# A change to a kernel

A Trainium2 kernel in raw Bass. Each change is traced through the code before it is run; then its result is given, and at the end why.

## The inputs

From the reference program:

~~~python
D_MODEL = 1024
BATCH = 1
SEQ = 1024
DEPTH = 2
GRID_W = 64
HEAD_DIM = 64
N_HEADS_A = D_MODEL // (2 * HEAD_DIM)
N_HEADS_B = D_MODEL // (4 * HEAD_DIM)
N_GROUPS_C = D_MODEL // (4 * HEAD_DIM)
WIDTH_A = N_HEADS_A * HEAD_DIM
WIDTH_B = N_HEADS_B * HEAD_DIM
WIDTH_C = N_GROUPS_C * HEAD_DIM
MIX_WIDTH = WIDTH_A + WIDTH_B + WIDTH_C
N_HEADS_TOTAL = MIX_WIDTH // HEAD_DIM
IN_WIDTH = 3 * WIDTH_A + 2 * WIDTH_B + WIDTH_C
NA_ROWS_MAX = 8
NA_COLS = 16
CHUNK = 128
D_FF = -(-8 * D_MODEL // (3 * 256)) * 256
EPS = 1e-6
NEG_INF = -1e9
kernel_name = "hybrid_natten_gmlp_fnet_encoder"
_drawn_inputs = setup_inputs
def setup_inputs(seed: int = 0) -> dict:
    key = jax.random.key(seed)
    ks = jax.random.split(key, 16)
    f32 = jnp.float32
    nrm = lambda k, shp, sc: jax.random.normal(k, shp, f32) * sc
    return {
        "x": jax.random.normal(ks[0], (BATCH, SEQ, D_MODEL), f32),
        "norm_mix_g": 1.0 + nrm(ks[1], (DEPTH, D_MODEL), 0.05),
        "w_in": nrm(ks[2], (DEPTH, D_MODEL, IN_WIDTH), D_MODEL ** -0.5),
        "rpb": nrm(ks[3], (DEPTH, N_HEADS_A, 2 * NA_ROWS_MAX - 1, 2 * NA_COLS - 1), 0.5),
        "gmlp_ln_g": 1.0 + nrm(ks[4], (DEPTH, WIDTH_B), 0.05),
        "gmlp_ln_b": nrm(ks[5], (DEPTH, WIDTH_B), 0.02),
        "w_spatial": nrm(ks[6], (DEPTH, N_HEADS_B, CHUNK, CHUNK), CHUNK ** -0.5),
        "b_spatial": 1.0 + nrm(ks[7], (DEPTH, N_HEADS_B, CHUNK), 0.1),
        "head_norm_g": 1.0 + nrm(ks[8], (DEPTH, MIX_WIDTH), 0.05),
        "w_out": nrm(ks[9], (DEPTH, MIX_WIDTH, D_MODEL), MIX_WIDTH ** -0.5),
        "norm_ffn_g": 1.0 + nrm(ks[10], (DEPTH, D_MODEL), 0.05),
        "w_gate": nrm(ks[11], (DEPTH, D_MODEL, D_FF), D_MODEL ** -0.5),
        "w_up": nrm(ks[12], (DEPTH, D_MODEL, D_FF), D_MODEL ** -0.5),
        "w_down": nrm(ks[13], (DEPTH, D_FF, D_MODEL), D_FF ** -0.5),
        "final_norm_g": 1.0 + nrm(ks[14], (D_MODEL,), 0.05),
    }
def setup_inputs(seed=0):
    import zlib
    import numpy as np
    out = dict(_drawn_inputs(seed))
    spreads = {}
    factors = {'gmlp_ln_g': 3.389, 'gmlp_ln_b': 7.662}
    for name, (base, spread) in spreads.items():
        noise = np.random.default_rng([zlib.crc32(name.encode()), seed]).standard_normal(out[name].shape)
        drawn = base * np.exp(spread * noise) if base else spread * noise
        out[name] = __import__('jax').numpy.asarray(drawn.astype(out[name].dtype))
    for name, factor in factors.items():
        out[name] = (out[name] * factor).astype(out[name].dtype)
    return out
~~~

## The kernel

This version passes the check below. Parts that the changes do not touch are left out, as marked.

~~~python
from contextlib import ExitStack
import numpy as np
import concourse.bass as bass
from concourse import mybir
F32 = mybir.dt.float32
F32R = mybir.dt.float32r
F16 = mybir.dt.float16
ALU = mybir.AluOpType
ACT = mybir.ActivationFunctionType
AX_X = mybir.AxisListType.X
P = 128
D, S, DEPTH = 1024, 1024, 2
KT_D = D // P
HALF = 512
DH = 64
CW = 2 * (DH + 1)
QUARTER = 256
HA = D // (2 * DH)
HB = D // (4 * DH)
WA, WB = HA * DH, HB * DH
IN_W = 3 * WA + 2 * WB + WB
FF = -(-8 * D // (3 * 256)) * 256
FT = FF // P
NI = FT // 2
EPS = 1e-6
GW = 64
GROWS = S // GW
KH, KW = 8, 16
QR, QC = 8, 16
KR, KC = 12, 32
NKEY = KR * KC
NJ = GW // QC
COMBO = [0, 1, 1, 2]
BAND = [min(max(QC * j - KW // 2, 0), GW - KC) for j in range(NJ)]
NEG = -1e9
TILES = [(0, 0), (0, 1), (1, 0), (1, 1), (2, 1), (2, 0), (3, 0), (3, 1)]
BIAS_BUF = [0, 1, 0, 1, 1, 0, 1, 0]
BIAS_NTH = [1, 1, 2, 2, 2, 2, 3, 3]
BIAS_GROUP = [3 * rr + COMBO[j] for j, rr in TILES]
NP = 4
ALL_SLOT = ([2, 5, 0, 1, 2, 0, 1, 2, 0, 1, 2, 6, 0, 1, 8, 9, 0, 10] + [7, 6, 10, 1, 4, 5, 11, 0]
            + [1, 2, 0, 1, 2, 0, 1, 2])
OUT_P, OUT_M, PIECES = 18, 26, 34
GROUPS = ("xc", "z", "v", "q", "k")
FIRST_P = (0, 2, 6, 10, 14, OUT_P)
COLUMN = dict(q=0, k=512, v=1024, z=1536, xc=2048)
SLOTS = 12
SPLIT_ORDER = [0, 1, 2, 3, 4, 5, 6, 7, 8, 14, 15, 9, 10, 12, 11, 13, 17, 16] + list(range(18, PIECES))
USED_ORDER = [0, 2, 3, 6, 7, 10, 11, 14, 15] + list(range(18, 25))
PER_SLOT = [sum(s == t for t in ALL_SLOT) for s in range(SLOTS)]
def nth_in_slot(p):
    return sum(t == ALL_SLOT[p] for t in ALL_SLOT[:p])
BANKS = [4, 5, 6, 7, 0, 1, 2, 3]
OUT_ORDER = [4, 5, 6, 7, 0, 1, 2, 3]
FFT_STEPS = 13
K_MAJOR = [(k, h) for k in range(KT_D) for h in range(2)]
LAST_FIRST = [(k, 1) for k in range(KT_D)] + [(k, 0) for k in range(KT_D)]
X_ORDER = [K_MAJOR, LAST_FIRST, LAST_FIRST]
PRODUCTS = (1, 2, 5, 6, 3, 7, 4)
OPERAND = ("b11", "b21", "t1", "t2", "b22", "t3", "t4")
DOWN_PRODUCTS = (1, 5, 6, 3, 7, 2, 4)
DOWN_OPERAND = ("b11", "t1", "t2", "b22", "t3", "b21", "t4")
SUM_NTH = {5: 0, 6: 1, 3: 2, 7: 3}
GU_STEPS, DN_STEPS = 14 * NI, 7 * NI
STEPS = GU_STEPS + DN_STEPS
LEAD, W_RING, T_RING, LAST = 4, 5, 7, 4
SUMS = 12 * NI
EVENTS = ("c11g", "c11u", "m11", "u2g", "u4g", "u2u", "u4u", "c12g", "c12u", "m12", "u3g", "c22g", "t1",
          "u3u", "c22u", "m22", "c21g", "t2", "t3", "c21u", "m21", "t4")
PER_PAIR = len(EVENTS)
EVENT_STEP = (2, 3, 3, 6, 6, 7, 7, 8, 9, 9, 10, 10, 10, 11, 11, 11, 12, 12, 12, 13, 13, 13)
FRONT = 4
ORDER = ([(p, j) for p in range(FRONT) for j in range(4)] + [(p, j) for p in range(FRONT) for j in range(4, 14)]
         + [(p, j) for p in range(FRONT, NI) for j in range(14)])
AT_STEP = {pj: q for q, pj in enumerate(ORDER)}
EVENT_NTH = {pe: n for n, pe in enumerate((p, e) for p, j in ORDER for e, k in zip(EVENTS, EVENT_STEP) if k == j)}
SILU_STEP = {"m11": 2, "m12": 8, "m22": 10, "m21": 12}
SILU_NTH = {pe: n for n, pe in enumerate((p, e) for p, j in ORDER for e, k in SILU_STEP.items() if k == j)}
RAW_ORDER = ([("b11", k) for k in range(4)] + [("b21", k) for k in range(4)]
# ... lines 80 to 82 left out
RAWS = len(RAW_ORDER)
X_ADDS = 44
def x_final(k, h):
    return (20, 28)[k >= 4] + k % 4 + 1 if h else (36, 40)[k >= 4] + k % 4 + 1
def summed(order, i):
    h = order[i][1]
    second = [j for j, (_, hh) in enumerate(order) if hh == h][1]
    last = max(i, second)
    return sum(order[j] != next(o for o in order if o[1] == order[j][1]) for j in range(last + 1))
KB = 1024
BASE = 16512
AT = dict(
    X=0, HH=32, HL=64,
    QH=96, KH=112, QL=128, KL=32, RAW=64, SQ=120,
    TW=96, EO=112, Z=120, T=128, AB=128, SQB=128,
    VN=96, UV=144, XC=160, VB0=152, VB1=160,
    ACC=192, RM=196, BIAS0=176, BIAS1=188, L=168, OT=174,
    ACC_FFN=196, WD=32, U=136,
)
SLOT_AT = [168, 176, 184, 192, 128, 136, 152, 144, 112, 120, 188, 160]
SQ_FFN_AT = [192, 194, 198]
OPERAND_AT = dict(t1=32, t2=48, b22=64, t3=80, b11=96, b21=112, t4=128)
GU_RAW_AT = [[144, 148], [152, 156]]
W_RING_AT = [160, 164, 168, 172, 176]
T_RING_AT = [144, 152, 180, 148, 156, 128, 132]
EARLY_AT = {1: 48, 2: 64}
EARLY_LAST_AT = 64
HIDDEN_AT = dict(ag2=180, au2=182, g11=184, g12=186, g22=188, g21=190, x0=192, x1=194, ag=196, au=198)
def build(nc, x, win, wout, wom, wg, wu, wd, bias, wsp, bsp, lng, lnb, gmix, ghead, gffn, gfin,
          tw, bd, ident, out):
    ctx = ExitStack()
    with ctx:
        def at(name, kb, shape, dt=F32):
            return nc.alloc_sbuf_tensor_at(name, shape, dt, offset=BASE + int(kb * KB))
        X = at("x_res", AT["X"], [P, KT_D, S])
        HH = at("h_hi", AT["HH"], [P, KT_D, S], F32R)
        HL = at("h_lo", AT["HL"], [P, KT_D, S], F32R)
        QH = at("q_hi", AT["QH"], [P, NP, S], F32R)
        QL = at("q_lo", AT["QL"], [P, NP, S], F32R)
        QR_ = at("q_raw", AT["QL"], [P, NP, S])
        SQA = at("att_sq", AT["QH"], [P, NP, S])
        KH_ = at("k_hi", AT["KH"], [P, NP, S], F32R)
        KL = at("k_lo", AT["KL"], [P, NP, S], F32R)
        KR_ = at("k_raw", AT["KL"], [P, NP, S])
        RAW = at("att_raw", AT["RAW"], [P, NP, S])
        VN = at("v_tok", AT["VN"], [P, S // P, WA])
        UV = at("uv_tok", AT["UV"], [P, 2, S // P, WB])
        XC = at("xc_tok", AT["XC"], [P, S // P, WB])
        MB, MC = UV[:, 0], XC[:, :, :]
        BIAS = [at(f"bias{n}", AT[f"BIAS{n}"], [P, HA, NKEY]) for n in range(2)]
        SQB = at("mix_sq", AT["SQB"], [P, 2, 8, WB])
        SQ = at("x_sq", AT["SQ"], [P, 4, HALF])
        ACC = at("x_sq_sum", AT["ACC"], [P, 2, HALF])
        RM = at("rstd_mix", AT["RM"], [P, 2, HALF])
        Z = at("dft8", AT["Z"], [P, 8, WB])
        EO = at("dft8_even_odd", AT["EO"], [P, 8, WB])
        T = at("dft8_sums", AT["T"], [P, 4, WB])
        AB = at("dft_t", AT["AB"], [P, 2, 5, 256])
        VB = [at("v_band0", AT["VB0"], [P, 4, WA]), at("v_band1", AT["VB1"], [P, 4, WA])]
        TW = at("twiddle", AT["TW"], [P, 5, 2, 256])
        L = at("logits", AT["L"], [P, 4, NKEY])
        OC = at("att_heads", AT["OT"], [P, NP, P])
        WH = [at(f"w_hi{s}", SLOT_AT[s], [P, 1024], F32R) for s in range(SLOTS)]
        WL = [at(f"w_lo{s}", SLOT_AT[s] + 4, [P, 1024], F32R) for s in range(SLOTS)]
        WR = [at(f"w_raw{s}", SLOT_AT[s] + 4, [P, 1024]) for s in range(SLOTS)]
        OUTS = at("out_t", AT["HH"], [P, KT_D, S])
        OPH = {n: at(f"{n}_hi", kb, [P, 4, HALF], F32R) for n, kb in OPERAND_AT.items()}
        OPL = {n: at(f"{n}_lo", kb + 8, [P, 4, HALF], F32R) for n, kb in OPERAND_AT.items()}
        OPH_RAW = {n: at(f"{n}_hi_raw", kb, [P, 4, HALF]) for n, kb in OPERAND_AT.items()}
        OPL_RAW = {n: at(f"{n}_lo_raw", kb + 8, [P, 4, HALF]) for n, kb in OPERAND_AT.items()}
        B11_RAW, B21_RAW = OPH_RAW["t4"], OPL_RAW["t4"]
        H12, H22 = OPL_RAW["t1"], OPL_RAW["b22"]
        T1_RAW, T2_RAW, T3_RAW, T4_RAW = OPH_RAW["t3"], OPL_RAW["t3"], OPH_RAW["t4"], OPL_RAW["t4"]
        GU_RAW = [[at(f"w_{'gu'[mx]}{i}", GU_RAW_AT[mx][i], [P, 1024]) for i in range(2)] for mx in range(2)]
        EARLY = {p: at(f"w_early{p}", kb, [P, 4, 1024]) for p, kb in EARLY_AT.items()}
        EARLY_LAST = at("w_early_last", EARLY_LAST_AT, [P, 4, HALF])
        SH = [at(f"s_hi{i}", kb, [P, HALF], F32R) for i, kb in enumerate(W_RING_AT)]
        SL = [at(f"s_lo{i}", kb + 2, [P, HALF], F32R) for i, kb in enumerate(W_RING_AT)]
        TH = [at(f"t_hi{i}", kb, [P, HALF], F32R) for i, kb in enumerate(T_RING_AT)]
        TL = [at(f"t_lo{i}", kb + 2, [P, HALF], F32R) for i, kb in enumerate(T_RING_AT)]
        TR = [at(f"t_raw{i}", kb + 2, [P, HALF]) for i, kb in enumerate(T_RING_AT)]
        HID = {n: at(f"hid_{n}", kb, [P, HALF]) for n, kb in HIDDEN_AT.items()}
        SQF = [at(f"y_sq{i}", kb, [P, HALF]) for i, kb in enumerate(SQ_FFN_AT)]
        ACCF = at("y_sq_sum", AT["ACC_FFN"], [P, HALF])
        WD = at("w_down", AT["WD"], [P, 4, NI, HALF])
        A11, A21, A12, A22 = (WD[:, n] for n in range(4))
        UT = at("u_sums", AT["U"], [P, 4, HALF])
        small = [200 * KB]
        def keep(name, shape, dt=F32):
            size = int(np.prod(shape[1:])) * (2 if dt == F16 else 4)
            t = nc.alloc_sbuf_tensor_at(name, shape, dt, offset=BASE + small[0])
            small[0] += -(-size // 32) * 32
            return t
        IDENT = keep("ident", [P, P])
        ONES = keep("ones", [P, P])
        shared = small[0]
        BD = keep("channel_dft", [P, 2, CW])
        WSP = keep("w_spatial_t", [P, HB, P])
        LNG = keep("ln_g", [P, WB])
        LNB = keep("ln_b", [P, WB])
        BSP = keep("b_spatial", [P, HB])
        RT = keep("rstd_tok", [P, 8])
        ST = keep("bn_stats", [P, 8, 6])
        MV = keep("mean_var", [P, 8, 2])
        LR = keep("ln_rstd", [P, 8])
        PT = nc.alloc_sbuf_tensor_at("probs_t", [P, 4, NKEY], F32, offset=BASE + shared)
        small[0] = shared + 4 * NKEY * 4
        for n, name in enumerate(("cu", "u4u", "t4")):
            HID[name] = nc.alloc_sbuf_tensor_at(f"hid_{name}", [P, HALF], F32, offset=BASE + shared + n * HALF * 4)
        GM = keep("g_mix", [P, KT_D])
        GH = keep("g_head", [P, KT_D])
        GF = keep("g_ffn", [P, KT_D])
        GO = keep("g_final", [P, KT_D])
        NHALF = keep("minus_half", [P, 32])
        EPS_T = keep("eps", [P, 1])
        SS = keep("head_ss", [P, 32])
        SR = keep("head_rstd", [P, 32])
        NM = keep("minus_max", [P, 4])
        JUNK = keep("table_warmer", [P, 1])
        SUM = keep("exp_sum", [P, 2, HA])
        S2 = keep("exp_sum_sq", [P, HA])
        RTF = keep("rstd_tok_ffn", [P, 4])
        assert BASE + small[0] <= 229368
        B = [ctx.enter_context(nc.psum_tensor(f"bank{i}", [P, HALF], F32)) for i in range(8)]
        def sem(name):
            return ctx.enter_context(nc.semaphore(name))
        x_landed = {k: sem(f"x_landed{k}") for k in (0, 1, 2, 4, 6, KT_D)}
        const_landed = sem("const_landed")
        layer_landed, gm_landed = sem("layer_landed"), sem("gm_landed")
        tw_landed, v_stored = sem("tw_landed"), sem("v_stored")
        bias_landed = [[sem(f"bias{n}_landed{x}") for x in range(2)] for n in range(2)]
        vb_landed = [sem("vb_landed0"), sem("vb_landed1")]
        w_landed = [sem(f"w_landed{s}") for s in range(SLOTS)]
        w_hi, w_ready, w_used = sem("w_hi"), sem("w_ready"), sem("w_used")
        first_landed, first_hi, first_lo = sem("first_landed"), sem("first_hi"), sem("first_lo")
        memsets = sem("memsets")
        dve_passed = sem("dve_passed")
        x_hi_made, x_lo_made, x_squared, x_summed, x_ssq = (
            sem(x) for x in ("x_hi_made", "x_lo_made", "x_squared", "x_summed", "x_ssq"))
        rt_stored, rm_landed = sem("rt_stored"), sem("rm_landed")
        acc_full = sem("acc_full")
        rt_var, rt_made = sem("rt_var"), sem("rt_made")
        xc_act, xc_dve, z_ev, v_act, v_dve = (
            sem(x) for x in ("xc_act", "xc_dve", "z_ev", "v_act", "v_dve"))
        q_raw, q_hi, q_lo, k_raw, k_hi, k_lo = (
            sem(x) for x in ("q_raw", "q_hi", "q_lo", "k_raw", "k_hi", "k_lo"))
        ln_stat, ln_var, ln_rstd, ln_step = sem("ln_stat"), sem("ln_var"), sem("ln_rstd"), sem("ln_step")
        sp_full, mb_made = sem("sp_full"), sem("mb_made")
        fft_step = sem("fft_step")
        dft_full, ab_act, ab_dve, cd_full, cd_done, mc_made = (
            sem("dft_full"), sem("ab_act"), sem("ab_dve"), sem("cd_full"), sem("cd_done"), sem("mc_made"))
        hs_sq, hs_red, hs_var, hs_rstd, hs_norm = (
            sem("hs_sq"), sem("hs_red"), sem("hs_var"), sem("hs_rstd"), sem("hs_norm"))
        bt_full, bt_hi, bt_lo = sem("bt_full"), sem("bt_hi"), sem("bt_lo")
        s_full, l_made, p_made, pt_full, pt_dve, pt_act, pv_done = (
            sem(x) for x in ("s_full", "l_made", "p_made", "pt_full", "pt_dve", "pt_act", "pv_done"))
        o_copied, o_turned = sem("o_copied"), sem("o_turned")
        o_eps, o_sq, o_red, o_var, o_rstd, o_norm = (
            sem(x) for x in ("o_eps", "o_sq", "o_red", "o_var", "o_rstd", "o_norm"))
        ot_full, raw_made, mix_hi, mix_lo = (sem(x) for x in ("ot_full", "raw_made", "mix_hi", "mix_lo"))
        out_full, out_added = sem("out_full"), sem("out_added")
        y_squared, y_summed, y_ssq, y_var, y_rstd, y_r = (
            sem(x) for x in ("y_squared", "y_summed", "y_ssq", "y_var", "y_rstd", "y_r"))
        op_raw, op_hi, op_lo = sem("op_raw"), sem("op_hi"), sem("op_lo")
        gu_landed = [[sem(f"w_{'gu'[mx]}{i}_landed") for i in range(2)] for mx in range(2)]
        s_sum, s_hi, s_lo, step_done = sem("s_sum"), sem("s_hi"), sem("s_lo"), sem("step_done")
        p1_copied, hid_made, silu_made = sem("p1_copied"), sem("hid_made"), sem("silu_made")
        hid_stored = {n: sem(f"{n}_stored") for n in OPERAND}
        t_landed = [sem(f"t_landed{i}") for i in range(T_RING)]
        t_hi, t_lo = sem("t_hi"), sem("t_lo")
        wd_landed = {n: sem(f"wd_{n}") for n in ("a11_0", "a11_1", "a11_2", "a21_0", "a21_1", "a12")}
        early_landed = {p: sem(f"early{p}_landed") for p in (1, 2, 3)}
        early_last_landed = sem("early_last_landed")
        p1_stored = sem("p1_stored")
        bank_full, x_added, u1_copied = sem("bank_full"), sem("x_added"), sem("u1_copied")
        quarter_full, out_made, stored = sem("quarter_full"), sem("out_made"), sem("stored")
        vscr = nc.dram_tensor("v_scratch", (S, WA), F32, kind="Internal").ap()
        hscr = {n: nc.dram_tensor(f"hidden_{n}", (NI, P, HALF), F32, kind="Internal").ap() for n in OPERAND}
        rscr = nc.dram_tensor("rstd_scratch", (S,), F32, kind="Internal").ap()
        pscr = nc.dram_tensor("first_products", (FRONT - 2, 2, P, HALF), F32, kind="Internal").ap()
        block = ctx.enter_context(nc.Block())
        def half(h):
            return slice(h * HALF, (h + 1) * HALF)
        def grid(ap):
            return ap.rearrange("p (r c) -> p r c", c=GW)
        def quarter(c):
            return slice(c * QUARTER, (c + 1) * QUARTER)
        def x_ready(e, l, k, h):
            if l:
                e.wait_ge(x_added, (l - 1) * X_ADDS + x_final(k, h))
            else:
                e.wait_ge(x_landed[k - k % 2 if k > 1 else k if k or not h else KT_D], 16)
        def split_nth(l, p):
            return l * PIECES + SPLIT_ORDER.index(p) + 1
        def used_nth(l, p):
            return l * len(USED_ORDER) + USED_ORDER.index(p) + 1
        def made(l, p, name):
            return l * NI * PER_PAIR + EVENT_NTH[p, name] + 1
        def chosen(p, j, name):
            if (p == 1 or p == 3 and j >= 4) and name in ("ag", "au"):
                return name + "2"
            if p == 1 and j < 4 and name == "g11":
                return "x0"
            if p in (2, 3) and j < 4:
                return {"ag": "g22", "au": "g21", "g11": "x1"}.get(name, name)
            return name
        def gate_up_bank(p, product, mx):
            if 0 < p < FRONT and product < 3:
                return {1: 2, 2: (p - 1) % 2}[product] + 3 * mx
            return {1: 0, 6: 0, 7: 0, 2: 1, 3: 1, 4: 1, 5: 2}[product] + 3 * mx
        def raw_nth(l, name, k):
            return l * RAWS + RAW_ORDER.index((name, k)) + 1
        def sum_nth(l, q):
            if q < GU_STEPS:
                p, j = ORDER[q]
                return l * SUMS + 8 * p + 2 * SUM_NTH[PRODUCTS[j // 2]] + j % 2 + 1
            i, p = divmod(q - GU_STEPS, NI)
            return l * SUMS + 8 * NI + NI * SUM_NTH[DOWN_PRODUCTS[i]] + p + 1
        def early_place(p, mx, column):
            return 2 * mx + column if p == 1 else mx + 2 - 2 * column
        def weight_block(q):
            if q < GU_STEPS:
                p, j = ORDER[q]
                if p == 3 and j < 4:
                    return EARLY_LAST[:, 2 * (j % 2) + 1 - j // 2, :]
                if p in (1, 2) and j < 4:
                    return EARLY[p][:, early_place(p, j % 2, j // 2), 0:HALF]
                block = {1: (0, 0), 2: (0, 1), 3: (0, 1), 4: (1, 1), 5: (1, 0), 6: (1, 0), 7: (1, 0)}[PRODUCTS[j // 2]]
                return GU_RAW[j % 2][block[0]][:, block[1] * HALF:(block[1] + 1) * HALF]
            i, p = divmod(q - GU_STEPS, NI)
            return {1: A11, 5: A21, 6: A21, 3: A11, 7: A21, 2: A12, 4: A22}[DOWN_PRODUCTS[i]][:, p, :]
        def q_view(t, b):
            return t[:, b // 2, :].rearrange("p (j h r c) -> p h r j c", j=NJ, h=2, c=QC)[:, b % 2]
        def q_bank(b, ap):
            return ap.rearrange("p (r j c) -> p r j c", j=NJ, c=QC)
        BATCHES = [4, 5, 6, 7, 0, 1, 2, 3]
        BATCH_BANK = [6, 7, 7, 7, 7, 7, 7, 7]
        SCORE_BANK = [0, 1, 4, 5]
        VALUE_BANK = 6
        TILE_BANK = [7, 7, 7, 7, 7, 7, 7, 6]
        def batch_out(t, b):
            k, q = 4 + b // 2, b % 2
            if b < 4:
                return t[:, k, half(q)]
            return t[:, k, :].rearrange("p (c a) -> p a c", a=8)[:, 4 * q:4 * q + 4, :]
        def batch_in(i):
            bank = B[BATCH_BANK[i]][:, :]
            return bank if BATCHES[i] < 4 else bank.rearrange("p (a c) -> p a c", a=4)
        def head_squares(tile):
            j, rr = TILES[tile]
            return SQA[:, :, (2 * j + rr) * P:(2 * j + rr + 1) * P]
        def raw_out(tile):
            j, rr = TILES[tile]
            return RAW[:, :, :].rearrange("p k (r c) -> p k r c", c=GW)[
                :, :, QR * rr:QR * (rr + 1), QC * j:QC * (j + 1)]
        @block.sync
        def _(sp):
            def load_constants(l):
                if l:
                    sp.dma_start(GM[:, :], gmix[l]).then_inc(gm_landed, 16)
                sp.dma_start(GH[:, :], ghead[l]).then_inc(layer_landed, 16)
                sp.dma_start(GF[:, :], gffn[l]).then_inc(layer_landed, 16)
                sp.dma_start(LNG[:, :], lng[l]).then_inc(layer_landed, 16)
                sp.dma_start(LNB[:, :], lnb[l]).then_inc(layer_landed, 16)
                sp.dma_start(BSP[:, :], bsp[l]).then_inc(layer_landed, 16)
                sp.dma_start(WSP[:, :, :], wsp[l]).then_inc(layer_landed, 16)
                sp.dma_start(BD[:, :, :], bd).then_inc(layer_landed, 16)
            def load_piece(l, p):
                s = ALL_SLOT[p]
                g = max(n for n in range(5) if FIRST_P[n] <= p)
                c0 = COLUMN[GROUPS[g]]
                per = 2 if g else 4
                kk = per * (p - FIRST_P[g])
                sp.dma_start(WR[s][:, :].rearrange("p (k n) -> p k n", k=per),
                             win[l, kk:kk + per, :, c0:c0 + 1024 // per].rearrange("k p n -> p k n"))\
                  .then_inc(w_landed[s], 16)
            def load_out(l, p):
                s = ALL_SLOT[p]
                src = wout[l, OUT_ORDER[p - OUT_P]] if p < OUT_M else wom[l, p - OUT_M]
                sp.dma_start(WR[s][:, :], src).then_inc(w_landed[s], 16)
            def load_gate_up(l, p, i, mx):
                sp.dma_start(GU_RAW[mx][i][:, :], (wg, wu)[mx][l, 2 * p + i]).then_inc(gu_landed[mx][i], 16)
            def store_hidden(l, p, operand, name, event):
                sp.wait_ge(hid_made, made(l, p, event))
                sp.dma_start(hscr[operand][p], HID[name][:, :]).then_inc(hid_stored[operand], 16)
            def load_hidden(l, r):
                i, p = divmod(r, NI)
                operand, t = DOWN_OPERAND[i], r % T_RING
                sp.wait_ge(hid_stored[operand], 16 * (l * NI + p + 1))
                if r >= T_RING:
                    sp.wait_ge(step_done, l * STEPS + GU_STEPS + r - T_RING + 1)
                elif T_RING_AT[t] < 144:
                    sp.wait_ge(step_done, l * STEPS + GU_STEPS)
                elif T_RING_AT[t] < 160:
                    sp.wait_ge(s_lo, l * STEPS + AT_STEP[NI - 1, (8, 9, 0, 12, 13)[r]] + 1)
                sp.dma_start(TR[t][:, :], hscr[operand][p]).then_inc(t_landed[t], 16)
            s = ALL_SLOT[0]
            c0 = COLUMN["xc"]
            sp.dma_start(WR[s][:, 0:WB], win[0, 0, :, c0:c0 + WB]).then_inc(first_landed, 16)
            sp.dma_start(GM[:, :], gmix[0]).then_inc(gm_landed, 16)
            sp.dma_start(WR[s][:, WB:1024].rearrange("p (k n) -> p k n", k=3),
                         win[0, 1:4, :, c0:c0 + WB].rearrange("k p n -> p k n")).then_inc(w_landed[s], 16)
            sp.wait_ge(x_landed[KT_D - 2], 16)
            load_constants(0)
            for l in range(DEPTH):
                if l:
                    sp.wait_ge(step_done, l * STEPS)
                load_piece(l, 2)
                load_piece(l, 3)
                if not l:
                    for dst, src in ((GO, gfin), (IDENT, ident)):
                        sp.dma_start(dst[:, :], src).then_inc(const_landed, 16)
                sp.dma_start(TW[:, :, :, :], tw).then_inc(tw_landed, 16)
                sp.wait_ge(w_used, used_nth(l, 0))
                load_piece(l, 4)
                sp.wait_ge(rt_made, l + 1)
                sp.dma_start(rscr.rearrange("(b p) -> p b", p=P), RT[:, :], allow_slow_non_contiguous=True).then_inc(rt_stored, 16)
                sp.wait_ge(w_used, used_nth(l, 2))
                load_piece(l, 5)
                sp.wait_ge(w_used, used_nth(l, 3))
                load_piece(l, 6)
                sp.wait_ge(rt_stored, 16 * (l + 1))
                sp.dma_start(RM[:, :, :], rscr.rearrange("(h n) -> h n", h=2).partition_broadcast(P))\
                  .then_inc(rm_landed, 16)
                sp.wait_ge(acc_full, l * 40 + 16)
                load_piece(l, 7)
                load_piece(l, 8)
                sp.wait_ge(dft_full, l * 6 + 6)
                load_piece(l, 14)
                load_piece(l, 15)
                sp.wait_ge(w_used, used_nth(l, 6))
                load_piece(l, 9)
                sp.wait_ge(w_used, used_nth(l, 7))
                load_piece(l, 10)
                sp.wait_ge(acc_full, l * 40 + 24)
                load_piece(l, 12)
                for n, b in enumerate(BANKS):
                    sp.wait_ge(v_dve if b % 2 else v_act, l * 4 + n // 2 + 1)
                    sp.dma_start(vscr[b * P:(b + 1) * P, :], VN[:, b, :]).then_inc(v_stored, 16)
                sp.wait_ge(sp_full, l * HB + HB)
                load_piece(l, 11)
                load_piece(l, 13)
                sp.wait_ge(w_used, used_nth(l, 10))
                load_piece(l, 17)
                def load_rows(j):
                    for r in range(4):
                        sp.dma_start(VB[j % 2][r * KC:(r + 1) * KC, :, :],
                                     vscr.rearrange("(n r w) d -> r w n d", r=4, w=GW)[
                                         r, BAND[j]:BAND[j] + KC]).then_inc(vb_landed[j % 2], 16)
                def load_bias(tile):
                    n = BIAS_BUF[tile]
                    for x in range(2):
                        last = max((t for t in range(tile) if BIAS_BUF[t] == n), default=None)
                        if last is not None:
                            sp.wait_ge(l_made, l * 64 + 8 * last + 4 * x + 4)
                        elif n:
                            sp.wait_ge(k_lo, l * 8 + 8)
                        else:
                            sp.wait_ge(acc_full, l * 40 + 32)
                        sp.dma_start(BIAS[n][:, 4 * x:4 * x + 4, :], bias[l, BIAS_GROUP[tile], :, 4 * x:4 * x + 4])\
                          .then_inc(bias_landed[n][x], 16)
                sp.wait_ge(w_used, used_nth(l, 11))
                sp.wait_ge(v_stored, (l + 1) * (8 * 16))
                load_rows(0)
                sp.wait_ge(acc_full, l * 40 + 32)
                load_piece(l, 16)
                load_bias(0)
                load_bias(1)
                load_bias(2)
                sp.wait_ge(bt_full, l * 8 + 4)
                load_rows(1)
                load_bias(3)
                sp.wait_ge(bt_full, l * 8 + 8)
                load_out(l, 18)
                for j in (2, 3):
                    sp.wait_ge(pv_done, l * 64 + 16 * (j - 1))
                    load_rows(j)
                load_bias(6)
                load_bias(7)
                sp.wait_ge(pv_done, l * 64 + 48)
                load_out(l, 19)
                sp.wait_ge(l_made, l * 64 + 56)
                load_out(l, 20)
                sp.wait_ge(l_made, l * 64 + 64)
                load_out(l, 21)
                load_out(l, 22)
                load_out(l, 23)
                sp.wait_ge(pv_done, l * 64 + 64)
                load_out(l, 24)
                sp.wait_ge(ot_full, l * 8 + 8)
                load_out(l, 25)
                sp.wait_ge(w_used, used_nth(l, 19))
                for i in range(2):
                    for mx in range(2):
                        load_gate_up(l, 0, i, mx)
                sp.wait_ge(w_used, used_nth(l, 21))
                load_out(l, 26)
                load_out(l, 27)
                for m in range(2, 8):
                    sp.wait_ge(out_full, l * 16 + 6 + m)
                    load_out(l, OUT_M + m)
                    if m in (2, 3):
                        for column in range(2):
                            for mx in range(2):
                                sp.dma_start(EARLY[m - 1][:, early_place(m - 1, mx, column), 0:HALF],
                                             (wg, wu)[mx][l, 2 * (m - 1), :, column * HALF:(column + 1) * HALF])\
                                  .then_inc(early_landed[m - 1], 16)
                def load_early_last(column, landed):
                    for mx in range(2):
                        sp.dma_start(EARLY_LAST[:, 2 * mx + 1 - column, :],
                                     (wg, wu)[mx][l, 6, :, column * HALF:(column + 1) * HALF]).then_inc(landed, 16)
                def store_first_products(p):
                    sp.wait_ge(p1_copied, (l * NI + p + 1) * 2)
                    for mx in range(2):
                        sp.dma_start(pscr[p - 2, mx], HID[("g22", "g21")[mx]][:, :]).then_inc(p1_stored, 16)
                sp.wait_ge(out_full, l * 16 + 16)
                load_early_last(0, early_landed[3])
                for p in range(NI):
                    if not 0 < p < FRONT:
                        store_hidden(l, p, "b11", "g11", "m11")
                    if p == 0:
                        sp.wait_ge(s_lo, l * STEPS + AT_STEP[2, 3] + 1)
                        load_early_last(1, early_last_landed)
                        store_hidden(l, 1, "b11", "x0", "m11")
                        store_first_products(2)
                        store_hidden(l, 2, "b11", "x1", "m11")
                        store_first_products(3)
                        store_hidden(l, 3, "b11", "x1", "m11")
                    if p + 1 < NI:
                        for mx in range(2):
                            sp.wait_ge(s_lo, l * STEPS + AT_STEP[p, 8 + mx] + 1)
                            load_gate_up(l, p + 1, 0, mx)
                        for mx in range(2):
                            sp.wait_ge(s_lo, l * STEPS + AT_STEP[p, 12 + mx] + 1)
                            load_gate_up(l, p + 1, 1, mx)
                    else:
                        for r in range(5):
                            load_hidden(l, r)
                    store_hidden(l, p, "t1", "g12", "t1")
                    store_hidden(l, p, "b22", "g22", "m22")
                    store_hidden(l, p, "t2", "x0", "t2")
                    store_hidden(l, p, "t3", "x1", "t3")
                    if p < FRONT - 1:
                        sp.wait_ge(hid_stored["b11"], 16 * (l * NI + p + 2))
                        sp.dma_start(HID["g11"][:, :], hscr["b11"][p + 1]).then_inc(early_landed[p + 1], 16)
                    store_hidden(l, p, "b21", "g21", "m21")
                    store_hidden(l, p, "t4", "t4", "t4")
                    if p < 2:
                        sp.wait_ge(p1_stored, 64 * (l + 1))
                        for mx in range(2):
                            sp.dma_start(HID[("ag", "au", "ag2", "au2")[2 * p + mx]][:, :], pscr[p, mx])\
                              .then_inc(early_landed[p + 2], 16)
                for r in range(5, DN_STEPS):
                    load_hidden(l, r)
                    if l + 1 < DEPTH:
                        if r == 20:
                            for n in OPERAND:
                                sp.wait_ge(hid_stored[n], 16 * (l + 1) * NI)
                            load_constants(l + 1)
                            load_piece(l + 1, 0)
                        if r == 66:
                            sp.wait_ge(x_added, l * X_ADDS + 36)
                            load_piece(l + 1, 1)
            for k in range(KT_D):
                sp.wait_ge(out_made, k + 1)
                sp.dma_start(out[k, :, half(1)], OUTS[:, k, half(1)]).then_inc(stored, 16)
            for c in range(2):
                for k in range(0, KT_D, c + 1):
                    sp.wait_ge(out_made, KT_D * (c + 1) + k + 1)
                    sp.dma_start(out[k, :, quarter(c)], OUTS[:, k, quarter(c)]).then_inc(stored, 16)
            sp.wait_ge(stored, 24 * 16)
        @block.gpsimd
        def _(pool):
            nc.gpsimd.memset(ONES[:, :], 1.0).then_inc(memsets, 1)
            nc.gpsimd.memset(NHALF[:, :], -0.5).then_inc(memsets, 1)
            nc.gpsimd.memset(EPS_T[:, :], EPS).then_inc(memsets, 1)
            pool.wait_ge(memsets, 3)
            def piece_lo(l, p):
                s = ALL_SLOT[p]
                pool.wait_ge(w_hi, split_nth(l, p))
                nc.gpsimd.tensor_tensor(WL[s][:, :], WR[s][:, :], WH[s][:, :], ALU.subtract).then_inc(w_ready, 1)
            def ffn_rstd(n):
                pool.wait_ge(y_var, n)
                nc.gpsimd.tensor_tensor(RTF[:, :], RTF[:, :], NHALF[:, 0:4], ALU.pow).then_inc(y_rstd, 1)
            pool.wait_ge(w_ready, 3)
            for l in range(DEPTH):
                piece_lo(l, 2 if l else 3)
                pool.wait_ge(rt_var, l + 1)
                nc.gpsimd.tensor_tensor(RT[:, :], RT[:, :], NHALF[:, 0:8], ALU.pow).then_inc(rt_made, 1)
                for p in (3, 4, 5, 6, 7, 8)[not l:]:
                    piece_lo(l, p)
                pool.wait_ge(ln_var, l + 1)
                nc.gpsimd.tensor_tensor(LR[:, :], LR[:, :], NHALF[:, 0:8], ALU.pow).then_inc(ln_rstd, 1)
                for p in (14, 15, 9, 10, 12, 11):
                    piece_lo(l, p)
                for n in range(2):
                    pool.wait_ge(hs_var, l * 2 + n + 1)
                    nc.gpsimd.tensor_tensor(SR[:, :], SS[:, :], NHALF[:, :], ALU.pow).then_inc(hs_rstd, 1)
                    if n == 0:
                        piece_lo(l, 13)
                for p in (17, 16):
                    piece_lo(l, p)
                for t in range(8):
                    pool.wait_ge(p_made, l * 64 + 8 * t + 8)
                    if t:
                        pool.wait_ge(o_var, l * 8 + t)
                    nc.gpsimd.tensor_tensor(S2[:, :], SUM[:, t % 2, :], SUM[:, t % 2, :], ALU.mult).then_inc(o_eps, 1)
                    pool.wait_ge(o_eps, l * 8 + t + 1)
                    pool.wait_ge(o_red, l * 8 + t + 1)
                    nc.gpsimd.tensor_tensor(SS[:, 0:HA], SS[:, 0:HA], S2[:, :], ALU.add).then_inc(o_var, 1)
                    pool.wait_ge(o_var, l * 8 + t + 1)
                    nc.gpsimd.tensor_tensor(SR[:, 0:HA], SS[:, 0:HA], NHALF[:, 0:HA], ALU.pow).then_inc(o_rstd, 1)
                    for p in {1: (18,), 5: (19, 20), 6: (21, 22)}.get(t, ()):
                        piece_lo(l, p)
                for p in range(23, 29):
                    piece_lo(l, p)
                ffn_rstd(2 * l + 1)
                for p in range(29, PIECES):
                    piece_lo(l, p)
                ffn_rstd(2 * l + 2)
                if l + 1 < DEPTH:
                    piece_lo(l + 1, 0)
                    pool.wait_ge(t_lo, (l + 1) * DN_STEPS)
                    piece_lo(l + 1, 1)
            ffn_rstd(2 * DEPTH + 1)
            for c in range(2):
                pool.wait_ge(y_var, 2 * DEPTH + 2 + c)
                nc.gpsimd.tensor_tensor(RTF[:, 2 * c:2 * c + 2], RTF[:, 2 * c:2 * c + 2], NHALF[:, 0:2], ALU.pow)\
                    .then_inc(y_rstd, 1)
        @block.scalar
        def _(act):
            c0 = COLUMN["xc"]
            for h in range(2):
                act.dma_start(X[:, 0, half(h)], x[0, :, half(h)]).then_inc(x_landed[KT_D * h], 16)
            act.wait_ge(memsets, 3)
            nc.scalar.activation(JUNK[:, :], EPS_T[:, :], ACT.Copy)
            act.wait_ge(first_landed, 16)
            act.dma_start(X[:, 1, :], x[1]).then_inc(x_landed[1], 16)
            for k in range(2, KT_D, 2):
                act.dma_start(X[:, k:k + 2, :], x[k:k + 2].rearrange("k p n -> p k n")).then_inc(x_landed[k], 16)
                if k == 2:
                    act.dma_start(WR[ALL_SLOT[1]][:, :].rearrange("p (k n) -> p k n", k=4),
                                  win[0, 4:8, :, c0:c0 + WB].rearrange("k p n -> p k n")).then_inc(w_landed[ALL_SLOT[1]], 16)
            def x_hi(l, k, h):
                x_ready(act, l, k, h)
                nc.scalar.activation(HH[:, k, half(h)], X[:, k, half(h)], ACT.Copy,
                                     scale=GM[:, k:k + 1]).then_inc(x_hi_made, 1)
            def x_square(l, i):
                order = X_ORDER[l]
                k, h = order[i]
                x_ready(act, l, k, h)
                if i >= 4:
                    act.wait_ge(x_summed, l * 14 + summed(order, i - 4))
                nc.scalar.activation(SQ[:, i % 4, :], X[:, k, half(h)], ACT.Square).then_inc(x_squared, 1)
            def piece_hi(l, p):
                s = ALL_SLOT[p]
                act.wait_ge(w_landed[s], 16 * (l * PER_SLOT[s] + nth_in_slot(p) + 1))
                nc.scalar.activation(WH[s][:, :], WR[s][:, :], ACT.Copy).then_inc(w_hi, 1)
            def ring_hi(l, q):
                if q >= W_RING:
                    act.wait_ge(step_done, l * STEPS + q - W_RING + 1)
                elif q < 2:
                    act.wait_ge(w_used, used_nth(l, 24))
                else:
                    act.wait_ge(out_full, l * 16 + (14 if q < 4 else 15))
                if q < GU_STEPS:
                    p, j = ORDER[q]
                    product, mx = PRODUCTS[j // 2], j % 2
                    if p == 3 and product == 1:
                        act.wait_ge(early_landed[3], 80 * l + 32)
# ... lines 653 to 674 left out
            def hidden_hi(l, r):
                t = r % T_RING
                act.wait_ge(t_landed[t], 16 * (l * NI + r // T_RING + 1))
                nc.scalar.activation(TH[t][:, :], TR[t][:, :], ACT.Copy).then_inc(t_hi, 1)
            def prepare_hi(l, q):
                if q < STEPS:
                    ring_hi(l, q)
                if GU_STEPS <= q < STEPS:
                    hidden_hi(l, q - GU_STEPS)
            def load_down(l, block, p0, p1, landed):
                src = wd[l].rearrange("(i f) p n -> f p i n", f=2)[(0, 0, 1, 1)[block], :, p0:p1,
                                                                 (0, 512, 0, 512)[block]:(512, 1024, 512, 1024)[block]]
                act.dma_start(WD[:, block, p0:p1, :], src).then_inc(wd_landed[landed], 16)
# ... lines 688 to 718 left out
            def block_square(k):
                if k > 1:
                    act.wait_ge(x_summed, 2 * max(k - 2, 1))
                pair = slice(2 * (k % 2), 2 * (k % 2) + 2)
                nc.scalar.activation(SQ[:, pair, :], X[:, k, :].rearrange("p (h n) -> p h n", h=2),
                                     ACT.Square).then_inc(x_squared, 2)
# ... lines 725 to 738 left out
            for l in range(DEPTH):
# ... lines 740 to 771 left out
                def channels(tiles, first):
                    n = tiles.stop - tiles.start
                    return B[tiles.start // 3][:, tiles.start % 3 * CW:(tiles.start % 3 + n) * CW]\
                        .rearrange("p (h d) -> p h d", d=DH + 1)[:, :, first]
                def mixed_tiles(t, n):
                    return MC.rearrange("p a (f h d) -> p (a f h) d", f=2, d=DH)[:, 2 * t:2 * (t + n), :]
# ... lines 778 to 818 left out
                def turned_odd(t):
                    act.wait_ge(pt_full, l * 64 + t + 1)
                    if t >= 4:
                        act.wait_ge(pv_done, l * 64 + t - 3)
                    nc.scalar.activation(PT[:, t % 4, :], B[3][:, 0:NKEY], ACT.Copy).then_inc(pt_act, 1)
                def batch_hi(i):
                    b = BATCHES[i]
                    k = 4 + b // 2
                    act.wait_ge(bt_full, l * 8 + i + 1)
                    nc.scalar.activation(batch_out(HH, b), batch_in(i), ACT.Copy,
                                         scale=GH[:, k:k + 1]).then_inc(bt_hi, 1)
                def head_square(tile):
                    act.wait_ge(o_turned, l * 8 + tile + 1)
                    nc.scalar.activation(head_squares(tile),
                                         B[TILE_BANK[tile]][:, :].rearrange("p (k q) -> p k q", q=P), ACT.Square,
                                         scale=(DH * EPS) ** -0.5).then_inc(o_sq, 1)
                def tile_raw(tile):
                    act.wait_ge(ot_full, l * 8 + tile + 1)
                    nc.scalar.activation(raw_out(tile),
                                         B[TILE_BANK[tile]][:, :].rearrange("p (k r c) -> p k r c", k=NP, c=QC),
                                         ACT.Copy).then_inc(raw_made, 1)
# ... lines 840 to 963 left out
        def _(dve):
            def x_lo(l, i):
                k, h = X_ORDER[l][i]
                dve.wait_ge(x_hi_made, l * 16 + i + 1)
                nc.vector.scalar_tensor_tensor(out=HL[:, k, half(h)], in0=X[:, k, half(h)], scalar=GM[:, k:k + 1],
                                               in1=HH[:, k, half(h)], op0=ALU.mult, op1=ALU.subtract)\
                    .then_inc(x_lo_made, 1)
# ... lines 971 to 985 left out
            def final_variance():
                dve.wait_ge(y_ssq, 2 * DEPTH + 1)
                nc.vector.tensor_scalar(RTF[:, :], B[3][:, 0:4], 1.0 / D, EPS, ALU.mult, ALU.add).then_inc(y_var, 1)
            def final_scale(k):
                dve.wait_ge(y_r, 2 * DEPTH + 1)
                dve.wait_ge(x_added, (DEPTH - 1) * X_ADDS + x_final(k, 1))
                nc.vector.scalar_tensor_tensor(out=OUTS[:, k, half(1)], in0=X[:, k, half(1)], scalar=GO[:, k:k + 1],
                                               in1=B[4][:, :], op0=ALU.mult, op1=ALU.mult).then_inc(out_made, 1)
            def quarter_add(j, c):
                dve.wait_ge(quarter_full, 4 * c + j + 1)
                cols = quarter(1) if c else half(0)
                nc.vector.tensor_tensor(X[:, 4 + j, cols], B[(0, 1, 2, 6)[j]][:, cols], X[:, 4 + j, cols], ALU.add)\
                    .then_inc(x_added, 1)
            def quarter_sum(j, c):
                dve.wait_ge(x_squared, DEPTH * 16 + 12 + 4 * c + j + 1)
                dve.wait_ge(x_summed, DEPTH * 14 + 10 + 4 * c + j)
                nc.vector.tensor_tensor(ACC[:, 0, quarter(c)], ACC[:, 0, quarter(c)], SQ[:, j, quarter(c)], ALU.add)\
                    .then_inc(x_summed, 1)
            def quarter_variance(c):
                dve.wait_ge(y_ssq, 2 * DEPTH + 2 + c)
                dve.wait_ge(y_r, 2 * DEPTH + 1)
                nc.vector.tensor_scalar(RTF[:, 2 * c:2 * c + 2], B[3][:, 2 * c:2 * c + 2], 1.0 / D, EPS,
                                        ALU.mult, ALU.add).then_inc(y_var, 1)
            def quarter_scale(k, c):
                dve.wait_ge(y_r, 2 * DEPTH + 2 + c)
                nc.vector.scalar_tensor_tensor(out=OUTS[:, k, quarter(c)], in0=X[:, k, quarter(c)], scalar=GO[:, k:k + 1],
                                               in1=B[5 - c][:, 0:QUARTER], op0=ALU.mult, op1=ALU.mult)\
                    .then_inc(out_made, 1)
# ... lines 1014 to 1052 left out
            def ring_lo(l, q):
                dve.wait_ge(s_hi, l * STEPS + q + 1)
                nc.vector.tensor_tensor(SL[q % W_RING][:, :], weight_block(q), SH[q % W_RING][:, :], ALU.subtract)\
                    .then_inc(s_lo, 1)
# ... lines 1057 to 1063 left out
            def first_rest(p, c0):
                s = ALL_SLOT[p]
                dve.wait_ge(w_hi, split_nth(0, p))
                nc.vector.tensor_tensor(WL[s][:, c0:1024], WR[s][:, c0:1024], WH[s][:, c0:1024],
                                        ALU.subtract).then_inc(w_ready, 1)
# ... lines 1069 to 1087 left out
            for l in range(DEPTH):
# ... lines 1089 to 1101 left out
                def fft(ins, wait=False):
                    ins.then_inc(fft_step, 1)
                    step[0] += 1
                    if wait:
                        dve.wait_ge(fft_step, l * FFT_STEPS + step[0])
# ... lines 1107 to 1167 left out
                def head_scale(n, m):
                    dve.wait_ge(hs_rstd, l * 2 + n + 1)
                    v = m.rearrange("p n (h d) -> p (n h) d", d=DH)
                    nc.vector.tensor_tensor(v, v, SR[:, :].rearrange("p (g a) -> p g a", a=1)
                                            .to_broadcast([P, 32, DH]), ALU.mult).then_inc(hs_norm, 1)
# ... lines 1173 to 1176 left out
                def query_rest(n):
                    b = BANKS[n]
                    dve.wait_ge(q_hi, l * 8 + n + 1)
                    nc.vector.tensor_tensor(q_view(QL, b), q_view(QR_, b), q_view(QH, b),
                                            ALU.subtract).then_inc(q_lo, 1)
# ... lines 1182 to 1188 left out
                def key_rest(b):
                    dve.wait_ge(k_hi, l * 8 + b + 1)
                    nc.vector.tensor_tensor(KL[:, b // 2, half(b % 2)], KR_[:, b // 2, half(b % 2)],
                                            KH_[:, b // 2, half(b % 2)], ALU.subtract).then_inc(k_lo, 1)
# ... lines 1193 to 1228 left out
                def turned_even(t):
                    dve.wait_ge(pt_full, l * 64 + t + 1)
                    if t >= 4:
                        dve.wait_ge(pv_done, l * 64 + t - 3)
                    nc.vector.tensor_copy(PT[:, t % 4, :], B[2][:, 0:NKEY]).then_inc(pt_dve, 1)
                def batch_lo(i):
                    b = BATCHES[i]
                    k = 4 + b // 2
                    dve.wait_ge(bt_hi, l * 8 + i + 1)
# ... lines 1238 to 1284 left out
                def add_out(i):
                    h, m = divmod(i, 8)
                    dve.wait_ge(out_full, l * 16 + i + 1)
                    nc.vector.tensor_tensor(X[:, m, half(h)], B[m % 6 if h else m][:, :], X[:, m, half(h)],
                                            ALU.add).then_inc(out_added, 1)
# ... lines 1290 to 1300 left out
                def y_variance(h):
                    dve.wait_ge(y_ssq, 2 * l + h + 1)
                    if h:
                        dve.wait_ge(y_r, 2 * l + 1)
                    nc.vector.tensor_scalar(RTF[:, :], B[6][:, 0:4], 1.0 / D, EPS, ALU.mult, ALU.add).then_inc(y_var, 1)
                def normed(dst, k, x_k, h):
                    dve.wait_ge(y_r, 2 * l + h + 1)
                    dve.wait_ge(out_added, l * 16 + 8 * h + x_k + 1)
                    nc.vector.scalar_tensor_tensor(out=dst[:, k, :], in0=X[:, x_k, half(h)], scalar=GF[:, x_k:x_k + 1],
                                                   in1=B[7 - h][:, :], op0=ALU.mult, op1=ALU.mult).then_inc(op_raw, 1)
# ... lines 1311 to 1401 left out
                def event(ins):
                    ins.then_inc(hid_made, 1)
# ... lines 1404 to 1409 left out
                    def overwrite(operand):
                        if stored_before:
                            dve.wait_ge(hid_stored[operand], stored_before)
                    def after(name):
                        dve.wait_ge(hid_made, made(l, p, name))
                    def combine(dst, bank, src, op=ALU.add):
                        event(nc.vector.tensor_tensor(g[dst][:, :], B[bank][:, :], g[src][:, :], op))
                    def gate_by(dst, src, event_made):
                        dve.wait_ge(silu_made, l * NI * 4 + SILU_NTH[p, event_made] + 1)
                        event(nc.vector.tensor_tensor(g[dst][:, :], g[dst][:, :], g[src][:, :], ALU.mult))
                    def difference(dst, a, b):
                        event(nc.vector.tensor_tensor(g[dst][:, :], g[a][:, :], g[b][:, :], ALU.subtract))
# ... lines 1422 to 1496 left out
                    def add(k, h, j, own):
                        full(j)
                        if own:
                            dve.wait_ge(x_added, l * X_ADDS + own)
                        nc.vector.tensor_tensor(X[:, k, half(h)], B[banks[j]][:, :], X[:, k, half(h)], ALU.add)\
                            .then_inc(x_added, 1)
# ... lines 1503 to 1508 left out
                    def add_sum(k, h, j, own):
                        dve.wait_ge(x_added, l * X_ADDS + own)
                        nc.vector.tensor_tensor(X[:, k, half(h)], UT[:, j, :], X[:, k, half(h)], ALU.add)\
                            .then_inc(x_added, 1)
# ... lines 1513 to 1597 left out
        def _(pe):
            pe.wait_ge(memsets, 3)
            def token_sums(out, acc, done):
                for t in range(4):
                    mm = nc.tensor.matmul(out[:, t:t + 1], acc[:, t * P:(t + 1) * P], ONES[:, 0:1], start=True, stop=True)
                mm.then_inc(done, 1)
            def token_parts(out, acc, start, stop):
                for t in range(4):
                    mm = nc.tensor.matmul(out[:, t:t + 1], acc[:, t * P:(t + 1) * P], ONES[:, 0:1],
                                          start=start and t == 0, stop=stop and t == 3)
                return mm
            def spread_rstd(bank, n):
                pe.wait_ge(y_rstd, n)
                for t in range(4):
                    mm = nc.tensor.matmul(bank[:, t * P:(t + 1) * P], RTF[:, t:t + 1].to_broadcast([P, P]), IDENT[:, :],
                                          start=True, stop=True)
                mm.then_inc(y_r, 1)
            def split3(bank, lh, ll, rh, rl, start, stop):
                nc.tensor.matmul(bank, lh, rh, start=start, stop=False)
                nc.tensor.matmul(bank, lh, rl, start=False, stop=False)
                return nc.tensor.matmul(bank, ll, rh, start=False, stop=stop)
            for l in range(DEPTH):
                def wait_piece(p):
                    pe.wait_ge(w_ready, split_nth(l, p))
                    return ALL_SLOT[p]
                def piece_done(p, mm):
                    if p in USED_ORDER:
                        mm.then_inc(w_used, 1)
# ... lines 1626 to 1685 left out
                def after_xc(n, b):
                    if b == 6:
                        pe.wait_ge(rt_var, l + 1)
                    elif b < 4:
                        pe.wait_ge(xc_dve if b % 2 else xc_act, l * 4 + 2 * (b // 2) + 2)
# ... lines 1691 to 1798 left out
                def turn_batch(i):
                    b = BATCHES[i]
                    pe.wait_ge(hs_norm, l * 2 + 2)
                    if i < 2:
# ... lines 1803 to 1807 left out
                    for n in range(4):
                        a = 4 * q + n
                        turn = IDENT[:, ::-1] if b >= 4 and a > 4 else IDENT[:, :]
                        mm = nc.tensor.transpose(B[BATCH_BANK[i]][:, n * P:(n + 1) * P],
                                                 src[:, a, f * P:(f + 1) * P], turn)
                    mm.then_inc(bt_full, 1)
                def out_product(p, k, m, h, bank, start, stop):
                    s = ALL_SLOT[p]
                    w = slice(m * P, (m + 1) * P)
                    return split3(B[bank][:, :], WH[s][:, w], WL[s][:, w], HH[:, k, half(h)], HL[:, k, half(h)],
                                  start, stop)
# ... lines 1819 to 1831 left out
                def turn_pair(i):
                    turn_probs(2 * i)
                    turn_probs(2 * i + 1)
# ... lines 1835 to 1973 left out
                def quarter_sums(src, c, start, stop):
                    for t in range(2 * c, 2 * c + 2):
                        mm = nc.tensor.matmul(B[3][:, t:t + 1], src[:, t * P:(t + 1) * P], ONES[:, 0:1],
                                              start=start and t == 2 * c, stop=stop and t == 2 * c + 1)
                    return mm
# ... lines 1979 to 2037 left out
def features(g):
    return np.ascontiguousarray(np.swapaxes(g.reshape(g.shape[:-1] + (KT_D, P)), -1, -2))
# ... lines 2040 to 2068 left out
def kernel(**inputs):
# ... lines 2070 to 2073 left out
    args = {n: nc.dram_tensor(f"in_{n}", a.shape, mybir.dt.from_np(a.dtype), kind="ExternalInput").ap()
            for n, a in arrays.items()}
    args["out"] = nc.dram_tensor("out_t_dram", (KT_D, P, S), F32, kind="ExternalOutput").ap()
# ... lines 2077 to 2080 left out
~~~

## The check

Each version is built for the chip and then run in the instruction-level simulator with its race detector on. The run must end, and the outputs must be finite and agree with the reference within bounds. A version can fail by a data race, a semaphore race, a deadlock, NaN or inf, wrong values, a read of memory that it has not written, or a refusal by the build. The simulator fills memory that was never written with NaN and refuses most reads of bytes that still belong to an earlier tile.

## Change 1, to the kernel above

~~~diff
--- before.py
+++ after.py
@@ -315,7 +315,7 @@
             return t[:, b // 2, :].rearrange("p (j h r c) -> p h r j c", j=NJ, h=2, c=QC)[:, b % 2]
         def q_bank(b, ap):
             return ap.rearrange("p (r j c) -> p r j c", j=NJ, c=QC)
-        BATCHES = [4, 5, 6, 7, 0, 1, 2, 3]
+        BATCHES = [4, 0, 5, 1, 6, 2, 7, 3]
         BATCH_BANK = [6, 7, 7, 7, 7, 7, 7, 7]
         SCORE_BANK = [0, 1, 4, 5]
         VALUE_BANK = 6
@@ -449,7 +449,7 @@
                 load_bias(0)
                 load_bias(1)
                 load_bias(2)
-                sp.wait_ge(bt_full, l * 8 + 4)
+                sp.wait_ge(bt_full, l * 8 + 7)
                 load_rows(1)
                 load_bias(3)
                 sp.wait_ge(bt_full, l * 8 + 8)
~~~

### Trace

1. Hunk 1 reorders `BATCHES` to `[4,0,5,1,6,2,7,3]`. It touches `turn_batch`, `batch_in`, `batch_out` and `batch_hi`, the sources MB (`UV[:, 0]`) and MC (`XC`), slices 4..7 of HH and HL, and banks 6 and 7. Hunk 2 raises the sync queue's wait before `load_rows(1)` from `bt_full >= 8l+4` to `8l+7`. It touches VB1, `bias_landed` for tile 3 and everything behind them on that queue.

2. Is every batch still turned once? The list is a permutation of 0..7. `batch_out` gives k = 4 + b//2, so the destinations in order are k = 6,4,6,4,7,5,7,5 with q = 0,0,1,0... The last digits need care: b = 4,0,5,1,6,2,7,3 gives q = b%2.

3. Corrected, q = 0,0,1,1,0,0,1,1. Each (k,q) pair occurs once. For b<4 the output is `t[:, k, half(q)]`; for b>=4 it is the strided view, a from 4q to 4q+3. No two batches share output elements.

4. Do the two ends of a bank agree on its shape? `batch_in(i)` chooses flat or `(a c)` by `BATCHES[i] < 4`, and `batch_out(HH, b)` chooses by b, with b = `BATCHES[i]`. At i=1 both are flat, b=0; at i=2 both are four by 128, b=5. The reversed identity is selected by `b >= 4 and a > 4`, so it follows b too. The GH column is k from b as well.

5. Are the sources ready for an MB batch at i=1? `turn_batch` waits `hs_norm >= 2l+2` at every i, which covers both normalisations in `head_scale`. MB and MC are therefore both finished before batch 0. The branch `if i < 2:` is partly left out; the bank it protects depends on i, and `BATCH_BANK` is unchanged.

6. VB1 bytes: `VB1=160`, 4*512*4 = 8 KiB, so 160..168 KiB. XC begins at 160 and has 8*256*4 = 8 KiB, the same bytes. Batches 4,5,6,7 read MC at i = 0,2,4,6. The last MC read completes as count 7, matching `8l+7`. The Trainium skill's page on TensorE says matmuls complete in program order, and a transpose is a matmul, so count 7 covers all MC reads. With count 4 only i = 0..3 would be covered; the new wait closes that.

7. MB bytes: UV at 144, MB is 144..152 KiB. Its batches now sit at i = 1,3,5,7, so the last read is count 8. VB0 is at 152..160 and misses MB. Slot 7 is at 144 and takes piece 18; `load_out(l, 18)` follows `bt_full >= 8l+8`. Slot 11 at 160 takes piece 24, after `pv_done >= 64l+64`. Both overwrites are ordered.

8. Could an earlier write to HH slices 4 or 5 hit a projection still reading them? At i=1 ScalarE now writes k=4 where it wrote k=6. `batch_hi` starts after `bt_full`, and PE completion order puts all previously issued products before it. The project code and the exact issue positions are left out. HL slices 4..7 lie at 80..96 KiB; RAW is 64..80 and SLOT_AT has no entry there.

9. Could the later wait deadlock? Before it the queue issues `load_bias(2)`, which needs tile 0 logits. After it come band 1 rows, needed by tile 2, and bias 3. If PE turns batch 6 only after a step that needs band 1, a cycle would form; the interleaving of turn_batch with the tiles is left out. The printed lines give one hint: batches share bank 7 with `TILE_BANK[0]`, and pool's `piece_lo(18)` at t=1 needs a piece loaded after count 8. That makes early turning plausible but does not prove it. No printed cycle exists.

10. Readers of the mixed slices: batch 0 and 1 (k=4) are now counts 2 and 4 instead of 5 and 6, and batches 2 and 3 (k=5) are 6 and 8 instead of 7 and 8. Slices 6 and 7 finish at 3 and 7 instead of 2 and 4. `OUT_ORDER` takes k = 4,5,6,7, and a reader that has waited for all of k=5 has count 8. Piece 18 itself is loaded only after all eight transposes, though the waits of out_early are left out.

11. Weighing: the riskiest new access is batch 7's MC read at i=6 against `load_rows(1)`, and `sp.wait_ge(bt_full, l * 8 + 7)` closes it exactly. Residual risk is the unseen placement of batches in the PE stream. No failure follows from the printed lines, so a pass is expected.

Verdict before the run: it passes the check (chance of passing: 80 in 100).

### Result

The version passed the check. It also gave the right result on a Trainium2 chip.

## Why change 1 passed

A near version failed with a data race:

~~~text
RaceCondition: Single-core race (core 0)
READ(xc_tok_62) without proper synchronization with prior op WRITE(v_band1_74) that updates vb_landed1 to 16, but this READ only waited on vb_landed1 >= 0. The prior op is SDMA packets on HWDGE queue of SP (qSPDynamicHW) engines 0,1,2,3,4,5,6,7,8,9,10,11,12,13,14,15 (#49 on engine 0).
Prior Instruction I-308 :  SP DMACopy wait:S[bt_full]>=4 out=[dt.float32@v_band1_74_set:[[2048, 32], [512, 4], [1, 512]]] in=[dt.float32@v_scratch_set+4096:[[512, 32], [131072, 4], [1, 512]]] queue=qSPDynamicHW mode=Copy oob_is_err=True cce_op=AluOpType.bypass single_packet=False ant_dge_precooked=True  update:S[vb_landed1]+=16
[cut]
~~~

From that version to this one:

~~~diff
--- before.py
+++ after.py
@@ -450,5 +450,5 @@
                 load_bias(1)
                 load_bias(2)
-                sp.wait_ge(bt_full, l * 8 + 4)
+                sp.wait_ge(bt_full, l * 8 + 7)
                 load_rows(1)
                 load_bias(3)
~~~

The easy place to break was the band-1 load over the channel data. `XC` and `v_band1` share an address: `XC=160` and `VB1=160`, 8 KiB each. Batches 4, 5, 6 and 7 read MC, which is `XC`. The old order ran them at i = 0..3, so `bt_full` at 8l+4 meant their reads were done. The new order `[4, 0, 5, 1, 6, 2, 7, 3]` puts them at i = 0, 2, 4, 6, so the last of them is counted at 8l+7, exactly what `sp.wait_ge(bt_full, l * 8 + 7)` waits for. That the count covers the earlier transposes rests on the Trainium skill's TensorE page: matmuls complete in program order.

The near version kept 8l+4. Its message names a READ of `xc_tok_62` against the WRITE of `v_band1_74` by I-308, which waited only for `S[bt_full]>=4`. At that count batches 6 and 7 (i = 4 and 6) could still be reading. The reader is likely one of their transposes; the message does not name the instruction.

The rest holds by code: both sides of each copy pick their view from `BATCHES[i]`, `turn_batch` waits `hs_norm` at 2l+2 for every i, and piece 18, whose slot lies on MB's bytes, still waits for 8l+8. The run ended, so the later wait makes no cycle.

The trace in hindsight. The forecast was right. Step 6 decided it: same bytes at 160 KiB, the last MC read at i = 6, count 7, and count 4 covering only i = 0..3. That is the near version's race. The false words in step 2 are "q = 0,0,1,0...": the fourth value is 1, and step 3 already gives 0,0,1,1,0,0,1,1. Steps 8, 9 and 10 left doubts on hidden lines: where the batches stand in the PE stream, the projections still reading HH, and the waits in `out_early`. Step 5's remark that the `if i < 2:` branch protects by i is a guess, as its body is left out. The clean run settles these for the simulator, and the chip result was right as well.

To carry over. When a list that sets the order of reads is permuted, find each wait on a count of those reads, list which reads the count now covers, and compare with the buffer that the waiting load overwrites.
